# A change to a kernel

A Trainium2 kernel in raw Bass. Each change is traced through the code before it is run; then its result is given, and at the end why.

## The inputs

From the reference program:

~~~python
D_MODEL = 1024
BATCH = 1
SEQ = 1024
DEPTH = 1
MEM_LEN = 256
EPS = 1e-6
NEG = -1e30
MAX_POS_OFFSET = 4096
MLA_HEADS = 4
MLA_NOPE = 64
MLA_ROPE = 32
MLA_V = 64
MLA_Q_RANK = 192
MLA_KV_RANK = 128
MLA_OUT = MLA_HEADS * MLA_V
ROPE_THETA = 10000.0
LRU_WIDTH = 512
LRU_BLOCKS = 8
LRU_BLOCK = LRU_WIDTH // LRU_BLOCKS
CONV_W = 4
LRU_C = 8.0
DIFF_HEADS = 4
DIFF_DK = 32
DIFF_DV = 2 * DIFF_DK
DIFF_QK = DIFF_HEADS * 2 * DIFF_DK
DIFF_OUT = DIFF_HEADS * DIFF_DV
MIX_WIDTH = MLA_OUT + LRU_WIDTH + DIFF_OUT
IN_SPLITS = (
    MLA_Q_RANK,
    MLA_Q_RANK + MLA_KV_RANK,
    MLA_Q_RANK + MLA_KV_RANK + MLA_ROPE,
    MLA_Q_RANK + MLA_KV_RANK + MLA_ROPE + LRU_WIDTH,
    MLA_Q_RANK + MLA_KV_RANK + MLA_ROPE + 2 * LRU_WIDTH,
    MLA_Q_RANK + MLA_KV_RANK + MLA_ROPE + 2 * LRU_WIDTH + DIFF_QK,
    MLA_Q_RANK + MLA_KV_RANK + MLA_ROPE + 2 * LRU_WIDTH + 2 * DIFF_QK,
)
N_BUCKETS = 32
MAX_DIST = 128
CROSS_HEADS = 4
CROSS_DH = D_MODEL // CROSS_HEADS
~~~

The reference program's inputs, by name, type and shape:

~~~text
x: float32 [1, 1024, 1024]
mem: float32 [1, 256, 1024]
positions: int32 [1, 1024]
rel_bias: float32 [32, 4]
norm_mix: float32 [1, 1024]
w_in: float32 [1, 1024, 2144]
mla_q_norm: float32 [1, 192]
mla_w_uq: float32 [1, 192, 384]
mla_kv_norm: float32 [1, 128]
mla_w_ukv: float32 [1, 128, 512]
lru_conv_w: float32 [1, 4, 512]
lru_conv_b: float32 [1, 512]
lru_w_a: float32 [1, 8, 64, 64]
lru_b_a: float32 [1, 8, 64]
lru_w_x: float32 [1, 8, 64, 64]
lru_b_x: float32 [1, 8, 64]
lru_lambda: float32 [1, 512]
diff_lambda: float32 [1, 4, 32]
diff_norm: float32 [1, 64]
out_norm_mla: float32 [1, 256]
out_norm_lru: float32 [1, 512]
w_out: float32 [1, 1024, 1024]
norm_cross: float32 [1, 1024]
norm_mem: float32 [1, 1024]
w_cq: float32 [1, 1024, 1024]
w_ckv: float32 [1, 1024, 2048]
w_co: float32 [1, 1024, 1024]
norm_ffn: float32 [1, 1024]
peer_w_q: float32 [1, 1024, 1024]
peer_keys: float32 [1, 2, 128, 64]
peer_u: float32 [1, 16384, 1024]
peer_v: float32 [1, 16384, 1024]
norm_final: float32 [1024]
~~~

## The kernel

This version passes the check below. Parts that the changes do not touch are left out, as marked.

~~~python
import math
from contextlib import ExitStack
import concourse.bass as bass
import numpy as np
from concourse import mybir
F32 = mybir.dt.float32
I32 = mybir.dt.int32
U32 = mybir.dt.uint32
ALU = mybir.AluOpType
ACT = mybir.ActivationFunctionType
AX_X = mybir.AxisListType.X
P = 128
D = 1024
KT = D // P
SEQ = 1024
NB = SEQ // P
MEM = 256
# ... lines 18 to 20 left out
MLA_H, NOPE, ROPE, MLA_V = 4, 64, 32, 64
Q_RANK, KV_RANK = 192, 128
MLA_SCALE = 1.0 / math.sqrt(NOPE + ROPE)
ROPE_THETA = 10000.0
LRU_W, LRU_G, CONV_W = 512, 64, 4
# ... lines 26 to 32 left out
HEADS, NKEYS, TOPK = 8, 128, 16
EXPERTS = HEADS * TOPK
HALF = 512
W_RING = 7
G_RING = 8
STEP = 8
STEPS = EXPERTS // STEP
# ... lines 40 to 45 left out
_COLS = [("mix", KT), ("cross", KT), ("mem", KT), ("ffn", KT), ("qn", 2), ("kvn", 1), ("yn", KT), ("conv_w", CONV_W * LT),
         ("conv_b", LT), ("gate_b", 2 * LT), ("lam", LT), ("freq", 1), ("sign", 1)]
COL, N_COLS = {}, 0
# ... lines 49 to 60 left out
ROUND = 1.5 * 2.0 ** 23
PIECES = [("norm_mix", 1.5), ("project_0", 3.9), ("project_1", 5.9), ("project_2", 4.2), ("latents", 0.9),
          ("project_3", 4.2), ("project_4", 2.4), ("mla_up", 1.5), ("conv", 0.8), ("gates", 2.8), ("recur", 2.1),
# ... lines 64 to 70 stand in the diff
def sum_index(j):
    return j - j // SHARE
def spans():
    total, done, out = sum(n for _, n in PIECES), 0, []
    for name, n in PIECES:
# ... lines 76 to 86 stand in the diff
SUM_SLOTS = G_RING - G_RING // SHARE
FIRST = EXPERTS // 2
EARLY = G_RING
END = EXPERTS + SUM_LAG
def program(nc, x, wstream, columns, w_uq, w_ukv, w_gates, keys_t, ffn_gain, final_gain, mem, positions, pos_cols,
            rel_bias, diff_lambda, peer_u, peer_v, out):
    with ExitStack() as ctx:
# ... lines 94 to 101 left out
        w_ring = sb("w_ring", [P, W_RING, HALF])
        ident = sb("ident", [P, P])
# ... lines 104 to 116 left out
        x_next = sb("x_next", [P, D])
        x_cur = sb("x_cur", [P, D])
        h_cur = sb("h_cur", [P, D])
        xs = sb("xs", [P, D])
        hT = sb("hT", [P, KT, P])
        e0 = sb("e0", [P, D])
        e1 = sb("e1", [P, D])
        pT = sb("pT", [P, KT, P])
        bias_t = sb("bias_t", [P, 2, SEQ])
        x_in = bias_t[:, 1, :]
        feat_a = sb("feat_a", [P, KT * P])
# ... lines 128 to 132 left out
        small = sb("small", [P, 128])
# ... lines 134 to 173 left out
        ahead = rows[:, 13, :]
# ... lines 175 to 184 left out
        ps_t = [pb("ps_t0", 512), pb("ps_t1", 512)]
# ... lines 186 to 191 left out
        w_landed = [sem(f"w_landed{i}") for i in range(W_RING)]
# ... lines 193 to 205 left out
        handed = sem("handed")
        squared, scaled, turned, hT_made = sem("squared"), sem("scaled"), sem("turned"), sem("hT_made")
# ... lines 208 to 221 left out
        k_ps, k_out = sem("key_ps"), sem("key_out")
        g_arg, g_exp = sem("g_arg"), sem("g_exp")
        x_copied, gain_landed = sem("x_copied"), sem("gain_landed")
        x_handed, ids_handed, v_ids_handed = sem("x_handed"), sem("ids_handed"), sem("v_ids_handed")
# ... lines 226 to 230 left out
        fin_sum, fin_sq, fin_made, fin_stored = sem("fin_sum"), sem("fin_sq"), sem("fin_made"), sem("fin_stored")
        class Steps:
            def __init__(self, semaphore):
                self.sem, self.origin, self.n = semaphore, 0, 0
            def start(self, origin):
                self.origin, self.n = origin, 0
# ... lines 237 to 241 left out
            def run(self, eng, ins):
                self.note(ins)
                self.settle(eng)
        def ge(eng, semaphore, value):
            if isinstance(value, int) and value <= 0:
                return
            eng.wait_ge(semaphore, value)
# ... lines 249 to 252 left out
        def place(b, i):
            if isinstance(b, int) and b == 0 and i < IN_SLICES:
                return i
            return b * BLOCK_SLICES + (MEM_SLICES + i)
        def products(b, i):
            return i if isinstance(b, int) and b == 0 and i <= IN_SLICES else b * BLOCK_SLICES + (MEM_SLICES + i)
        def slot_of(n):
            return (n - MEM_SLICES) % W_RING
# ... lines 261 to 269 stand in the diff
                if self.bp is not None:
                    for p in range(self.at, r):
                        self.position(self.bp, p)
                elif self.opening is not None:
                    for p in range(self.at, r):
                        self.opening(p)
                self.at = max(self.at, r)
            def part(self, share):
                self.to(int(self.first + share * (self.last - self.first)))
# ... lines 279 to 284 stand in the diff
        def counter(eng, name):
# ... lines 286 to 291 stand in the diff
        def wait_more(eng, semaphore, waited, n):
            eng.wait_ge(semaphore, eng.snap(waited) + n)
            eng.reg_add(waited, waited, n)
        block = ctx.enter_context(nc.Block())
        @block.sync
        def _(sp):
            def load_w(i, n):
                slot = slot_of(n) if isinstance(n, int) else (i - MEM_SLICES) % W_RING
                ge(sp, w_used, n - W_RING + 1)
                sp.dma_start(w_ring[:, slot, :], wstream[i]).then_inc(w_landed[slot], 16)
            sp.dma_start(cols[:, :], columns).then_inc(cols_in, 16)
            sp.dma_start(x_in[:, :], x[0:P, :]).then_inc(x_landed, 16)
            sp.dma_start(table[:, :], rel_bias.partition_broadcast(P)).then_inc(rows_in, 16)
            sp.dma_start(g_cur[:, 0:4 * DK], diff_lambda.partition_broadcast(P)).then_inc(rows_in, 16)
            for i in range(W_RING):
# ... lines 307 to 330 left out
            def store_rows():
# ... lines 332 to 337 left out
                with sp.Else():
                    for reg, value in ((row_at, P), (col_at, 0), (row_step, P), (col_step, 0)):
                        sp.reg_mov(reg, value)
                    with sp.Fori(0, NB) as b:
# ... lines 342 to 344 left out
                            sp.dma_start(bias_rows[h, bass.ds(b * P + P, P), 0:SEQ], rows[:, h, :]).then_inc(pre["stored"], 16)
                    sp.wait_ge(pre["stored"], 16 * (NB + 1) * (DIFF_H + 1))
# ... lines 347 to 353 stand in the diff
                at, left = sp.snap(row_at, min_val=0, max_val=SEQ), sp.snap(col_at, min_val=0, max_val=SEQ)
                sp.wait_ge(ones_made, 1)
                if turn == 1:
                    sp.wait_ge(x_copied, b + 1)
                else:
                    ge(sp, bias_used, b * (DIFF_H + 1) + max(turn - 1, 0))
                sp.dma_start(bias_t[:, turn % 2, :], bias_rows[h, bass.ds(at, P), bass.ds(left, SEQ)]).then_inc(bias_landed[turn % 2], 16)
                if h == DIFF_H - 1:
# ... lines 362 to 369 stand in the diff
            def load_rope(b):
                sp.wait_ge(ones_made, 1)
                ge(sp, q_rope, b)
                ge(sp, k_rope, b)
                sp.dma_start(rope_t[NOPE:NOPE + ROPE, :, :],
                             rope_d[:, :, bass.ds(b * P, P)].rearrange("c r t -> r c t")).then_inc(rope_landed, 16)
            per_tile = 2
            w_at = {"project_0": (0, 3), "project_1": (3, 7), "project_2": (7, 11), "project_3": (11, 15),
                    "project_4": (15, 17), "mix_out": (17, 25), "cross_q": (25, 33), "cross_out": (33, 41),
# ... lines 379 to 393 stand in the diff
                    store_rows()
                    load_bias(b, DIFF_H)
                    load_bias(b, 0)
# ... lines 397 to 403 stand in the diff
                    load_w(i, IN_SLICES + i)
                elif MEM_SLICES <= i < MEM_SLICES + W_RING:
# ... lines 406 to 412 stand in the diff
                sp.wait_ge(ones_made, 1)
                sp.wait_ge(ids_handed, 2 * b + 2)
                sp.dma_start(e1[:, :], final_gain.partition_broadcast(P)).then_inc(gain_landed, 16)
# ... lines 416 to 423 stand in the diff
        def _(pool):
            pool.memset(ident[:, :], 0.0).then_inc(pool_step, 1)
# ... lines 426 to 428 left out
            pool.affine_select(out=ident[:, :], in_=ident[:, :], compare_op=ALU.not_equal, fill=1.0, base=0,
# ... lines 430 to 486 left out
            with pool.Else():
# ... lines 488 to 501 left out
                pool.wait_ge(pre["steps"], 1)
                pool.wait_ge(pre["curve_ps"], 1)
                pool.iota(ahead.bitcast(I32), [[1, SEQ]], base=0, channel_multiplier=-1).then_inc(ahead_made, 1)
                pool.wait_ge(ahead_made, 1)
                pool.tensor_copy(ahead, ahead.bitcast(I32)).then_inc(ahead_made, 1)
# ... lines 507 to 540 left out
        def _(pe):
# ... lines 542 to 545 left out
            def block_slice(b, i):
# ... lines 547 to 552 left out
                pe.wait_ge(w_landed[slot], 16 * (BLOCK_SLICES // W_RING) * b + 16 * (ahead_of + i // W_RING + 1))
# ... lines 554 to 559 left out
            def turn_mem():
                for t in range(MT):
                    pe.wait_ge(pre["xs"], t + 1)
                    for k in range(KT):
                        ins = pe.transpose((ps_sum, ps_s)[t][:, k * P:(k + 1) * P], mem_x[t][:, k * P:(k + 1) * P], ident[:, :])
                    ins.then_inc(pre["turned"], 1)
            def mem_piece(i):
                if i == 0:
                    pe.wait_ge(pre["memT"], 2 * MT)
                if i < 2 * KT:
# ... lines 570 to 573 left out
                    at = (f // 2) % 2 * HALF + (f % 2) * MEM
                    for k in range(4):
                        kt = 4 * half + k
                        ins = pe.matmul(ps_sum[:, at:at + MEM], w[:, k, :], mem_t[:, kt, :], start=(kt == 0), stop=(kt == KT - 1))
# ... lines 578 to 586 left out
            def opening(p):
                if MEM_AT <= p < MEM_AT + MEM_SLICES:
                    mem_piece(p - MEM_AT)
# ... lines 590 to 598 stand in the diff
                    w = block_slice(b, 2 * i + half).rearrange("p (k c) -> p k c", k=4)
                    for k in range(4):
                        kt = 4 * half + k
                        ins = pe.matmul(dst, w[:, k, :], hT[:, kt, :], start=(kt == 0), stop=(kt == KT - 1))
                    ins.then_inc(w_used, 1)
            def project(b, g, first, n):
                if g == 0:
                    pe.wait_ge(hT_made, 6 * b + 2)
                if g >= 2:
                    pe.wait_ge(proj_out[g - 2], b + 1)
                for i in range(n):
                    pace.part(i / n)
                    dst = ps_p[g % 2][:, i * P:(i + 1) * P]
                    if g < 4:
                        col_tile(b, first + i, dst)
                    else:
                        for half in range(2):
                            w = block_slice(b, 2 * (first + i) + half).rearrange("p (k c) -> p k c", k=4)
                            for k in range(4):
                                kt = 4 * half + k
                                ins = pe.matmul(dst, hT[:, kt, :], w[:, k, :], start=(kt == 0), stop=(kt == KT - 1))
                            ins.then_inc(w_used, 1)
            def latents(b):
                pe.wait_ge(lat_sq, b + 1)
                sq = pT
                pe.matmul(ps_t[0][:, 0:P], ones[:, :], sq[:, 0, :], start=True, stop=False)
                pe.matmul(ps_t[0][:, 0:P], ones[0:64, :], sq[0:64, 1, :], start=False, stop=True)
                pe.matmul(ps_t[0][:, P:2 * P], ones[:, :], sq[:, 2, :], start=True, stop=True).then_inc(lat_sum, 1)
            def mla_up(b):
# ... lines 628 to 639 left out
                pe.matmul(ps_t[1][:, 0:MLA_H * MLA_V], latent_n[:, 2, :], wukv[:, 1, :], start=True, stop=True).then_inc(up_v, 1)
            def gates(b):
# ... lines 642 to 720 left out
            def mix_out(b):
# ... lines 722 to 755 left out
            def peer_scores(b):
                pe.wait_ge(q_out, 4 * b + 4)
                for g in range(2):
# ... lines 759 to 764 left out
                    ins.then_inc(k_ps, 1)
            front = {
                "norm_mix": lambda b: turn_x(b, 0), "latents": latents, "mla_up": mla_up, "gates": gates, "recur": recur,
                "join": join, "mix_out": mix_out, "norm_cross": lambda b: turn_x(b, 1),
                "cross_q": lambda b: queries(b, 0, 25), "cross_scores": cross_scores, "cross_mix": cross_mix,
                "cross_out": cross_out, "norm_ffn": lambda b: turn_x(b, 2), "peer_q": lambda b: queries(b, 1, 41),
                "peer_scores": peer_scores,
# ... lines 772 to 777 stand in the diff
            def add_row(bp, p):
                j = p - SUM_LAG
                if j >= 0 and not on_vector(j):
                    n = sum_index(j)
                    pe.wait_ge(diag_made, bp * SUM_ROWS + n + 1)
                    pe.wait_ge(v_landed[j % G_RING], bp * (16 * EXPERTS // G_RING) + 16 * (j // G_RING + 1))
                    if j == 0:
                        ge(pe, fin_sum, bp)
# ... lines 786 to 792 left out
            def first_project():
                project(0, 0, 0, 3)
                curves()
            def second_project():
                project(0, 1, 3, 4)
                turn_mem()
            def first_up():
                pe.wait_ge(consts_in, 80)
                pe.wait_ge(pre["curve"], DIFF_H)
                mla_up(0)
# ... lines 803 to 815 stand in the diff
        @block.scalar
        def _(act):
            def copy(dst, src, scale=1.0):
                return act.activation(dst, src, ACT.Copy, scale=scale)
# ... lines 820 to 829 stand in the diff
                    if t:
                        act.wait_ge(pre["square"], t)
                    act.activation(pT[:, :, :].rearrange("p a b -> p (a b)"), mem_x[t][:, :], ACT.Square,
                                   accum_out=small[:, 122 + t:123 + t]).then_inc(pre["square"], 1)
            def out_curves():
                act.wait_ge(pre["curve_ps"], 1)
                for h in range(DIFF_H):
                    copy(curve[h][:, 0:near], bc(ps_t[1][:, h * P:h * P + 1], [P, near]))
                    copy(curve[h][:, near:SEQ], ps_t[1][:, h * P:(h + 1) * P]).then_inc(pre["curve"], 1)
            def early_exps():
                act.wait_ge(pre["abs"], 1)
                act.activation(small[:, 12:12 + LT], small[:, 8:8 + LT], ACT.Exp, scale=-1.0).then_inc(pre["exp"], 1)
                act.wait_ge(pre["lamsum"], 1)
                act.activation(lam_t[:, 2:4], lam_t[:, 0:2], ACT.Exp).then_inc(pre["lamexp"], 1)
            def spread_angles():
                act.wait_ge(cols_in, 16)
                at, own = slice(COL["freq"], COL["freq"] + 2), slice(NOPE, NOPE + ROPE)
                for a in (0, 1, 3):
                    copy(cols[a * ROPE:(a + 1) * ROPE, at], cols[own, at]).then_inc(pre["spread"], 1)
# ... lines 849 to 857 left out
            def opening(p):
# ... lines 859 to 869 left out
            def project_0(b):
                pace.part(1)
                act.wait_ge(w_used, products(b, 6))
                copy(latent.rearrange("p a t -> p (a t)"), ps_p[0][:, 0:3 * P])
                copy(k_swap[NOPE:NOPE + ROPE, :], ps_p[0][96:128, P:2 * P]).then_inc(proj_out[0], 1)
            def project_1(b):
                pace.part(1)
                act.wait_ge(w_used, products(b, 14))
                copy(q_diff.rearrange("p a t -> p (a t)"), ps_p[1][:, 0:2 * P], DIFF_SCALE)
                copy(k_diff[:, :, bass.ds(b * P, P)], ps_p[1][:, 2 * P:4 * P].rearrange("p (a t) -> p a t", a=2)).then_inc(proj_out[1], 1)
            def project_2(b):
                pace.part(1)
                act.wait_ge(w_used, products(b, 22))
                copy(conv_in[:, :, CONV_W - 1:], ps_p[0][:, :].rearrange("p (a t) -> p a t", a=LT)).then_inc(proj_out[2], 1)
# ... lines 884 to 889 stand in the diff
                act.wait_ge(w_used, products(b, 34))
                copy(v_diff[:, bass.ds(b, 1), :].rearrange("p a c -> p (a c)"), ps_p[0][:, 0:2 * P]).then_inc(proj_out[4], 1)
            def mla_up(b):
                act.wait_ge(up_q, b + 1)
                copy(e1[NOPE:NOPE + ROPE, 0:512], ps_p[1][96:128, :]).then_inc(q_swap, 1)
# ... lines 895 to 898 left out
                copy(v_mla[:, bass.ds(b, 1), :].rearrange("p a c -> p (a c)"), ps_t[1][:, 0:MLA_H * MLA_V]).then_inc(kv_out, 1)
            def gates(b):
                pace.part(0.1)
                act.wait_ge(q_rope, b + 1)
                for a, dst in ((0, lru_t), (1, lru_i)):
                    act.wait_ge(gate_ps, 2 * b + a + 1)
                    for i in range(LT):
                        ins = act.activation(dst[:, i, :], ps_t[a][:, i * P:(i + 1) * P], ACT.Tanh,
# ... lines 907 to 918 left out
            def exp_scores(b, n, buf):
                act.wait_ge(s_max, 12 * b + n + 1)
                keys_n = key_tiles(b) * P
                act.activation(buf[:, 0:keys_n], buf[:, 0:keys_n], ACT.Exp, bias=small[:, 32 + n:33 + n],
                               accum_out=small[:, 48 + n:49 + n]).then_inc(s_exp, 1)
            def out_pT(b, m):
                n = key_tiles(b) // 2
                for g in range(2):
                    act.wait_ge(p_turned, 16 * b + (2 * m + g + 1))
                    copy(pT[:, n * g:n * g + n, :].rearrange("p a t -> p (a t)"), ps_t[g][:, 0:n * P]).then_inc(pT_made, 1)
# ... lines 929 to 939 left out
            def queries(b, n):
                for g in range(2):
                    pace.part((g + 1) / 2)
                    act.wait_ge(w_used, products(b, (50, 82)[n] + 8 * (g + 1)))
                    copy(feat_a[:, g * 512:(g + 1) * 512], ps_p[g][:, :], CROSS_SCALE if n == 0 else 1.0).then_inc(q_out, 1)
            def cross_scores(b):
                act.wait_ge(c_max, b + 1)
                for h in range(CROSS_H):
                    ins = act.activation(e0[:, h * MEM:(h + 1) * MEM], ps_s[:, h * MEM:(h + 1) * MEM], ACT.Exp,
                                         bias=small[:, 64 + h:65 + h], accum_out=small[:, 68 + h:69 + h])
                ins.then_inc(c_exp, 1)
            def cross_mix(b):
                pace.part(0.6)
                for g in range(2):
                    act.wait_ge(c_turned, 2 * b + g + 1)
                    copy(pT[:, 4 * g:4 * g + 4, :].rearrange("p a t -> p (a t)"), ps_t[g][:, :]).then_inc(c_pT, 1)
# ... lines 956 to 959 left out
            def peer_scores(b):
                for g in range(2):
                    act.wait_ge(k_ps, 2 * b + g + 1)
                    copy((e0, e1)[g][:, :], ps_s[:, :]).then_inc(k_out, 1)
# ... lines 964 to 967 left out
            front = {
                "norm_mix": lambda b: square_x(b, 0), "project_0": project_0, "project_1": project_1, "project_2": project_2,
                "project_3": project_3, "project_4": project_4, "mla_up": mla_up, "gates": gates,
# ... lines 971 to 976 stand in the diff
                front[f"diff_{h}"] = lambda b, h=h: diff(b, h)
            def position(bp, p):
                if p % STEP == STEP - 1 and p < EXPERTS:
                    s = p // STEP
                    act.wait_ge(u_used, bp * EXPERTS + (G_RING + (s + 1) * STEP))
                    act.activation(acts[:, s * STEP:(s + 1) * STEP], dots[:, s * STEP:(s + 1) * STEP], ACT.Gelu).then_inc(acts_made, 1)
                j = p - DIAG_LAG
                if 0 <= j < EXPERTS and not on_vector(j):
                    n = sum_index(j)
                    if j % STEP == 0:
                        act.wait_ge(coef_made, bp * STEPS + (j // STEP + 1))
                    act.wait_ge(v_used, bp * SUM_ROWS + (n + SUM_SLOTS - 3))
                    act.activation(diag[:, n % 4, :], ident[:, :], ACT.Copy, scale=coef[:, j:j + 1]).then_inc(diag_made, 1)
            def finish(bp):
                act.wait_ge(fin_sum, bp + 1)
                act.activation(e0[:, :], x_cur[:, :], ACT.Square, accum_out=out_stat[:, 0:1]).then_inc(fin_sq, 1)
                act.wait_ge(ones_made, 1)
                act.wait_ge(fin_made, bp + 1)
                act.dma_start(out[bass.ds(bp * P, P), :], x_cur[:, :]).then_inc(fin_stored, 16)
            def first_norm():
                square_x(0, 0)
                spread_angles()
                square_mem()
            def first_project():
                project_0(0)
                out_curves()
            def second_project():
                project_1(0)
                rope_sines()
# ... lines 1006 to 1018 stand in the diff
            pace.to(END)
            finish(NB - 1)
        @block.vector
        def _(dve):
            steps = Steps(dve_step)
            scores_waited, keys_waited, top_waited = (counter(dve, n) for n in ("scores_waited", "keys_waited", "top_waited"))
            def run(ins):
                steps.run(dve, ins)
            def rsqrt(y, v, t, step=run):
                step(dve.tensor_scalar(t.bitcast(I32), v.bitcast(I32), 1, None, ALU.logical_shift_right))
                step(dve.tensor_scalar(y.bitcast(I32), t.bitcast(I32), -1.0, float(0x5F3759DF), ALU.mult, ALU.add))
                for _ in range(3):
                    step(dve.scalar_tensor_tensor(t, y, -0.5, y, ALU.mult, ALU.mult))
                    step(dve.tensor_tensor(t, t, v, ALU.mult))
                    step(dve.scalar_tensor_tensor(y, t, 1.5, y, ALU.add, ALU.mult))
            prep = Steps(prep_step)
            lam4, neg4, e4, s4, q4, r4 = (small[:, 8 + LT * i:8 + LT * (i + 1)] for i in (0, 2, 1, 3, 4, 5))
# ... lines 1036 to 1044 left out
            def buckets():
# ... lines 1046 to 1056 left out
                for h in range(DIFF_H):
                    dve.tensor_scalar(on_diag[:, h, :], ident[:, :], by_away[:, h:h + 1], None, ALU.mult).then_inc(pre["on_diag"], 1)
            def scale_mem():
                for t in range(MT):
# ... lines 1061 to 1063 left out
                    dve.tensor_scalar(mem_x[t][:, :], mem_x[t][:, :], small[:, 125:126], None, ALU.mult).then_inc(pre["xs"], 1)
                    dve.wait_ge(pre["xs"], t + 1)
# ... lines 1066 to 1072 left out
            def positions_read():
# ... lines 1074 to 1097 left out
                prepare(dve.tensor_copy(flag[:, :], small[:, 127:128]))
                dve.nop().then_inc(pre["flag"], 1)
            def lambdas():
                dl, out_scratch = g_cur[:, 0:4 * DK], e1
# ... lines 1102 to 1106 left out
                dve.tensor_tensor(steps_t[:, :], table[:, DIFF_H:], table[:, 0:(BUCKETS - 1) * DIFF_H], ALU.subtract)\
                   .then_inc(pre["steps"], 1)
                dve.wait_ge(pre["lamsum"], 1)
            def decays():
# ... lines 1111 to 1121 left out
                prepare(dve.tensor_scalar(lru_c[:, 0:LT], r4, -4.0, None, ALU.mult))
                prepare(dve.tensor_scalar(lru_c[:, LT:2 * LT], r4, 4.0, None, ALU.mult))
                dve.wait_ge(pre["lamexp"], 1)
# ... lines 1125 to 1142 stand in the diff
                    dve.tensor_tensor(hT[:, 4 * g:4 * g + 4, :], ps_t[g][:, :].rearrange("p (a t) -> p a t", a=4),
                                      bc(col(gain, 4 * g, 4).unsqueeze(2), [P, 4, P]), ALU.mult).then_inc(hT_made, 1)
            def latents(b):
                dve.wait_ge(proj_out[0], b + 1)
                dve.tensor_tensor(pT[:, 0:3, :], latent, latent, ALU.mult).then_inc(lat_sq, 1)
                pace.part(0.7)
                dve.wait_ge(lat_sum, b + 1)
                steps.note(dve.tensor_scalar(pT[:, 3, :], ps_t[0][:, 0:P], 1.0 / Q_RANK, EPS, ALU.mult, ALU.add))
                run(dve.tensor_scalar(pT[:, 4, :], ps_t[0][:, P:2 * P], 1.0 / KV_RANK, EPS, ALU.mult, ALU.add))
                flat = pT[:, :, :].rearrange("p a t -> p (a t)")
                rsqrt(flat[:, 5 * P:7 * P], flat[:, 3 * P:5 * P], flat[:, 0:2 * P])
                dve.scalar_tensor_tensor(latent_n[:, 0, :], latent[:, 0, :], col("qn", 0), pT[:, 5, :], ALU.mult, ALU.mult)
                dve.scalar_tensor_tensor(latent_n[0:64, 1, :], latent[0:64, 1, :], col("qn", 1)[0:64, :], pT[0:64, 5, :],
                                         ALU.mult, ALU.mult)
                dve.scalar_tensor_tensor(latent_n[:, 2, :], latent[:, 2, :], col("kvn"), pT[:, 6, :], ALU.mult, ALU.mult)\
                   .then_inc(lat_n, 1)
            def mla_up(b):
                rr = slice(NOPE, NOPE + ROPE)
                dve.wait_ge(rope_landed, 16 * b + 16)
                steps.note(dve.tensor_tensor(pT[rr, 3, :], latent[rr, 1, :], rope_t[rr, 0, :], ALU.mult))
# ... lines 1163 to 1166 left out
                straight = e1[rr, 512:1024].rearrange("p (a t) -> p a t", a=MLA_H)
                swapped = e1[rr, 0:512].rearrange("p (a t) -> p a t", a=MLA_H)
# ... lines 1169 to 1174 left out
            def conv(b):
# ... lines 1176 to 1185 left out
            def gates(b):
# ... lines 1187 to 1213 left out
            def masked_max(b, n, buf, bias):
# ... lines 1215 to 1218 left out
                dve.tensor_scalar(small[:, 32 + n:33 + n], small[:, 16 + n:17 + n], -1.0, None, ALU.mult).then_inc(s_max, 1)
# ... lines 1220 to 1246 left out
            def join(b):
# ... lines 1248 to 1262 left out
                dve.tensor_tensor(o, o, bc(small[:, 96:100].unsqueeze(2), [P, DIFF_H, DV]), ALU.mult).then_inc(y_made, 1)
# ... lines 1264 to 1269 left out
            def add_out(b, first):
                for n in range(2):
                    pace.part((n + 1) / 2)
                    dve.wait_ge(w_used, products(b, first + KT * (n + 1)))
                    dve.tensor_tensor(x_next[:, n * 512:(n + 1) * 512], x_next[:, n * 512:(n + 1) * 512],
                                      ps_s[:, n * 512:(n + 1) * 512], ALU.add).then_inc(out_added, 1)
            def cross_scores(b):
                dve.wait_ge(c_ps, b + 1)
                run(dve.tensor_reduce(small[:, 60:64], ps_s[:, :].rearrange("p (h m) -> p h m", h=CROSS_H), AX_X, ALU.max))
                dve.tensor_scalar(small[:, 64:68], small[:, 60:64], -1.0, None, ALU.mult).then_inc(c_max, 1)
# ... lines 1280 to 1287 left out
            def top16(values, indices, sources, share0, share1):
                n = len(sources)
                for first in (0, 8):
# ... lines 1291 to 1293 left out
                    for v, s in zip(values, sources):
                        dve.max(v[:, first:first + 8], s).then_inc(top_step, 1)
                    part(1)
                    wait_more(dve, top_step, top_waited, n)
                    for v, i, s in zip(values, indices, sources):
                        dve.max_index(i[:, first:first + 8], v[:, first:first + 8], s).then_inc(top_step, 1)
                        if first == 0:
                            dve.match_replace(s, v[:, 0:8], s, -3.0e38).then_inc(top_step, 1)
                    wait_more(dve, top_step, top_waited, 2 * n if first == 0 else n)
            def top(b, g):
                pace.part(0.2)
                wait_more(dve, k_out, keys_waited, 1)
                at = range(8 * g, 8 * g + 8)
                top16([top_v[:, a, :] for a in at], [top_i[:, a, :] for a in at],
                      [(e0, e1)[g][:, k * NKEYS:(k + 1) * NKEYS] for k in range(8)], 0.2, 1.0)
            def choose(b, g):
# ... lines 1310 to 1326 left out
                steps.note(dve.tensor_scalar(pick_i[:, 0, c4], flat_i, 4, None, ALU.logical_shift_right))
# ... lines 1328 to 1344 left out
                run(dve.tensor_reduce(small[:, 106:106 + HEADS], g3, AX_X, ALU.add))
                run(dve.reciprocal(small[:, 114:114 + HEADS], small[:, 106:106 + HEADS]))
                run(dve.tensor_tensor(g3, g3, bc(small[:, 114:114 + HEADS].unsqueeze(2), [P, HEADS, TOPK]), ALU.mult))
            def hand_first_ids(b):
                dve.tensor_copy(ids_u[:, 0:FIRST], ids_next[:, 0:FIRST]).then_inc(ids_handed, 1)
            def hand_ids(b):
                if isinstance(b, int):
                    dve.wait_ge(consts_in, 80)
                dve.wait_ge(u_used, b * EXPERTS + G_RING)
                dve.tensor_copy(ids_u[:, FIRST:], ids_next[:, FIRST:]).then_inc(ids_handed, 1)
                dve.tensor_tensor(h_cur[:, :], xs[:, :], ffn_row[:, :], ALU.mult).then_inc(handed, 1)
                dve.wait_ge(handed, b + 1)
            def hand_over(b):
                dve.wait_ge(v_used, b * SUM_ROWS + SUM_SLOTS)
                dve.tensor_copy(ids_v[:, :], ids_next[:, :]).then_inc(v_ids_handed, 1)
                ge(dve, coef_made, b * STEPS)
                steps.note(dve.tensor_copy(g_cur[:, :], g_next[:, :]))
                ge(dve, fin_stored, 16 * b)
                dve.tensor_copy(x_cur[:, :], x_next[:, :]).then_inc(x_handed, 1)
                dve.wait_ge(x_handed, b + 1)
# ... lines 1365 to 1371 stand in the diff
                "choose_0": lambda b: choose(b, 0), "choose_1": lambda b: choose(b, 1),
            }
            for h in range(4):
                front[f"mla_{h}"] = lambda b, h=h: mla(b, h)
                front[f"diff_{h}"] = lambda b, h=h: diff(b, h)
            def multiply_row(bp, p):
                dve.wait_ge(u_landed[p % G_RING], bp * (16 * EXPERTS // G_RING) + 16 * (p // G_RING + 1))
                row = u_rows[:, p % G_RING, :]
                dve.tensor_tensor_reduce(row, row, h_cur[:, :], 1.0, 0.0, ALU.mult, ALU.add, dots[:, p:p + 1]).then_inc(u_used, 1)
            def position(bp, p):
                if EARLY <= p < EXPERTS:
                    multiply_row(bp, p)
                if EXPERTS <= p < EXPERTS + EARLY and not isinstance(bp, int):
                    multiply_row(bp + 1, p - EXPERTS)
                j = p - SUM_LAG
                if j >= 0 and on_vector(j):
                    dve.wait_ge(v_landed[j % G_RING], bp * (16 * EXPERTS // G_RING) + 16 * (j // G_RING + 1))
                    dve.wait_ge(v_added, bp * (EXPERTS // SHARE) + (j + G_RING) // SHARE)
                    dve.wait_ge(coef_made, bp * STEPS + (j // STEP + 1))
# ... lines 1391 to 1393 left out
                if done >= STEP and done % STEP == 0 and done <= EXPERTS:
                    s = done // STEP - 1
                    dve.wait_ge(acts_made, bp * STEPS + s + 1)
                    a = slice(s * STEP, (s + 1) * STEP)
                    dve.tensor_tensor(coef[:, a], g_cur[:, a], acts[:, a], ALU.mult).then_inc(coef_made, 1)
            def finish(bp):
                dve.wait_ge(v_used, bp * SUM_ROWS + (SUM_ROWS + SUM_SLOTS))
                dve.wait_ge(v_added, bp * (EXPERTS // SHARE) + (EXPERTS + G_RING) // SHARE)
                dve.tensor_tensor(x_cur[:, :], x_cur[:, :], ps_sum[:, :], ALU.add).then_inc(fin_sum, 1)
                dve.wait_ge(fin_sq, bp + 1)
                run(dve.tensor_scalar(out_stat[:, 1:2], out_stat[:, 0:1], 1.0 / D, EPS, ALU.mult, ALU.add))
                rsqrt(out_stat[:, 2:3], out_stat[:, 1:2], out_stat[:, 3:4])
                dve.wait_ge(gain_landed, 16 * bp + (0 if isinstance(bp, int) else 16))
                dve.scalar_tensor_tensor(x_cur[:, :], x_cur[:, :], out_stat[:, 2:3], e1[:, :], ALU.mult, ALU.mult)\
                   .then_inc(fin_made, 1)
            dve.nop().then_inc(u_used, G_RING)
            dve.nop().then_inc(v_added, G_RING // SHARE)
            def first_latents():
# ... lines 1412 to 1415 left out
                lambdas()
                latents(0)
# ... lines 1418 to 1443 stand in the diff
           lru_w_a, lru_b_a, lru_w_x, lru_b_x, lru_lambda, diff_lambda, diff_norm, out_norm_mla, out_norm_lru, w_out,
           norm_cross, norm_mem, w_cq, w_ckv, w_co, norm_ffn, peer_w_q, peer_keys, peer_u, peer_v, norm_final):
# ... lines 1446 to 1456 left out
    at = np.cumsum([0, Q_RANK, KV_RANK, ROPE, LRU_W, LRU_W, 256, 256, 256])
    c_q, c_kv, k_r, x_l, g_l, q_d, k_d, v_d = (w[:, at[i]:at[i + 1]] for i in range(8))
# ... lines 1459 to 1466 left out
    for name, a in (("mix", norm_mix), ("cross", norm_cross), ("mem", norm_mem), ("ffn", norm_ffn), ("kvn", mla_kv_norm),
# ... lines 1468 to 1493 left out
    ins = {
        "x": A(x)[0], "wstream": wstream, "columns": columns, "w_uq": w_uq, "w_ukv": w_ukv, "w_gates": w_gates, "keys_t": keys_t,
        "ffn_gain": A(norm_ffn)[0], "final_gain": A(norm_final), "mem": A(mem)[0], "positions": A(positions)[0],
        "pos_cols": A(positions)[0].reshape(NB, P).T,
        "rel_bias": A(rel_bias).reshape(-1), "diff_lambda": A(diff_lambda)[0].reshape(-1), "peer_u": A(peer_u)[0],
        "peer_v": A(peer_v)[0],
    }
    ins = {k: np.ascontiguousarray(v) for k, v in ins.items()}
# ... lines 1502 to 1507 left out
~~~

## The check

Each version is built for the chip and then run in the instruction-level simulator with its race detector on. The run must end, and the outputs must be finite and agree with the reference within bounds. A version can fail by a data race, a semaphore race, a deadlock, NaN or inf, wrong values, a read of memory that it has not written, or a refusal by the build. The simulator fills memory that was never written with NaN and refuses most reads of bytes that still belong to an earlier tile.

## Change 1, to the kernel above

~~~diff
--- before.py
+++ after.py
@@ -64,7 +64,10 @@
           ("mla_0", 3.8), ("mla_1", 3.4), ("mla_2", 2.6), ("mla_3", 2.4), ("diff_0", 3.9), ("diff_1", 4.4),
           ("diff_2", 4.5), ("diff_3", 4.4), ("join", 1.4), ("mix_out", 8.9), ("norm_cross", 1.5), ("cross_q", 8.5),
           ("cross_scores", 0.8), ("cross_mix", 1.5), ("cross_out", 8.9), ("norm_ffn", 1.5), ("peer_q", 8.5),
-          ("peer_scores", 1.5), ("top_0", 3.9), ("choose_0", 7.5), ("top_1", 5.0), ("choose_1", 9.0)]
+          ("next_square", 0), ("peer_scores", 1.5), ("top_0", 3.9), ("next_norm", 0), ("next_0", 0), ("next_1", 0),
+          ("next_2", 0), ("choose_0", 7.5), ("next_3", 0), ("next_4", 0), ("top_1", 5.0), ("choose_1", 9.0)]
+FIRST_STAGES = ["norm_mix"] + [f"project_{g}" for g in range(5)]
+NEXT_STAGES = ["next_square", "next_norm"] + [f"next_{g}" for g in range(5)]
 FRONT_END = EXPERTS
 def on_vector(j):
     return j % SHARE == SHARE - 1
@@ -76,11 +79,12 @@
         out.append((name, FRONT_END * done / total, FRONT_END * (done + n) / total))
         done += n
     return out
+TENSOR_STOPS = VECTOR_STOPS = SCALAR_STOPS = None
 MEM_AT = 24
-LOOPS = [(1, 4, 4), (4, 6, 6), (6, NB, NB)]
+LOOPS = [(1, 4, 4), (4, 6, 6), (6, NB - 1, NB), (NB - 1, NB, NB)]
 GATE_LAG = 1
 DIAG_LAG = STEP + 2
-SUM_LAG = STEP + 3
+SUM_LAG = STEP + 5
 GATHER_LAG = STEP + 4
 SHARE = 8
 SUM_ROWS = EXPERTS - EXPERTS // SHARE
@@ -261,9 +265,10 @@
         def landings(n):
             return sum(1 for m in range(n + 1) if slot_of(m) == slot_of(n))
         class Pace:
-            def __init__(self, position, opening=None):
-                self.position, self.opening, self.at, self.bp = position, opening, 0, None
+            def __init__(self, position, opening=None, stops=None):
+                self.position, self.opening, self.stops, self.at, self.bp = position, opening, stops, 0, None
                 self.first = self.last = 0
+                self.ahead = iter(())
             def start(self, bp):
                 self.at, self.bp = 0, bp
             def to(self, r):
@@ -279,6 +284,8 @@
             def run(self, front, b):
                 for name, self.first, self.last in spans():
                     if name in front:
+                        if self.bp is not None:
+                            self.ahead = iter(())
                         self.part(0)
                         front[name](b)
                 self.to(FRONT_END)
@@ -286,6 +293,8 @@
             reg = eng.alloc_register(name)
             eng.reg_mov(reg, 0)
             return reg
+        def stages(front, last=False):
+            return {n: f for n, f in front.items() if n not in FIRST_STAGES and not (last and n in NEXT_STAGES)}
         wide = [NB]
         def key_tiles(b):
             return 2 if isinstance(b, int) else wide[0]
@@ -347,7 +356,7 @@
                 sp.nop()
             def front_loads(b, c0, c1):
                 for i in range(c0, c1):
-                    if not isinstance(b, int) or i >= W_RING:
+                    if not (isinstance(b, int) and b == 0 and i < W_RING):
                         load_w(MEM_SLICES + i, place(b, i))
             def load_bias(b, h):
                 turn = (h + 1) % (DIFF_H + 1)
@@ -362,8 +371,6 @@
                     sp.reg_add(row_at, row_at, row_step)
                     sp.reg_sub(col_at, col_at, col_step)
             def load_x(b):
-                if isinstance(b, int):
-                    return
                 sp.wait_ge(ones_made, 1)
                 ge(sp, bias_used, b * (DIFF_H + 1) - 1)
                 sp.dma_start(x_in[:, :], x[bass.ds(b * P, P), :]).then_inc(x_landed, 16)
@@ -379,15 +386,19 @@
                     "peer_q": (41, 49)}
             ahead_slices = W_RING
             front = {n: (lambda b, r=r: front_loads(b, per_tile * r[0], per_tile * r[1])) for n, r in w_at.items()}
-            front["norm_mix"] = load_x
+            for g in range(5):
+                front[f"next_{g}"] = lambda b, g=g: front[f"project_{g}"](b + 1)
+            def cross_q(b):
+                load_x(b + 1)
+                front_loads(b, per_tile * 25, per_tile * 33)
             def project_3(b):
                 front_loads(b, per_tile * 11, per_tile * 15)
-                if isinstance(b, int):
+                if isinstance(b, int) and b == 0:
                     store_rope()
                 load_rope(b)
             def project_4(b):
                 front_loads(b, per_tile * 15, per_tile * 17)
-                if isinstance(b, int):
+                if isinstance(b, int) and b == 0:
                     for i in range(W_RING):
                         load_w(i, IN_SLICES + i)
                     store_curves()
@@ -397,7 +408,6 @@
                     return
                 load_bias(b, DIFF_H)
                 front_loads(b, per_tile * 17, per_tile * 17 + ahead_slices)
-                load_bias(b, 0)
             def opening(p):
                 i = p - MEM_AT + W_RING
                 if W_RING <= i < MEM_SLICES:
@@ -406,7 +416,7 @@
                     front_loads(0, IN_SLICES + (i - MEM_SLICES), IN_SLICES + (i - MEM_SLICES) + 1)
             def mix_out(b):
                 front_loads(b, per_tile * 17 + ahead_slices, per_tile * 25)
-            front["project_3"], front["project_4"], front["mix_out"] = project_3, project_4, mix_out
+            front["project_3"], front["project_4"], front["mix_out"], front["cross_q"] = project_3, project_4, mix_out, cross_q
             for h in range(1, DIFF_H):
                 front[f"diff_{h - 1}"] = lambda b, h=h: load_bias(b, h)
             def load_gain(b):
@@ -416,8 +426,13 @@
             pace = Pace(None, opening)
             pace.run(front, 0)
             pace = Pace(None)
-            with sp.Fori(1, NB) as b:
-                pace.run(front, b)
+            front["latents"] = lambda b: load_bias(b, 0)
+            with sp.Fori(1, NB - 1) as b:
+                pace.run(stages(front), b)
+                load_gain(b)
+            front["cross_q"] = lambda b: front_loads(b, per_tile * 25, per_tile * 33)
+            with sp.Fori(NB - 1, NB) as b:
+                pace.run(stages(front, last=True), b)
                 load_gain(b)
             sp.wait_ge(fin_stored, 16 * NB)
         @block.gpsimd
@@ -590,9 +605,10 @@
             def turn_x(b, n):
                 pace.part(0.6)
                 pe.wait_ge(scaled, 3 * b + n + 1)
+                src = xs if n else feat_a
                 for g in range(2):
                     for k in range(4):
-                        ins = pe.transpose(ps_t[g][:, k * P:(k + 1) * P], xs[:, (4 * g + k) * P:(4 * g + k + 1) * P], ident[:, :])
+                        ins = pe.transpose(ps_t[g][:, k * P:(k + 1) * P], src[:, (4 * g + k) * P:(4 * g + k + 1) * P], ident[:, :])
                     ins.then_inc(turned, 1)
             def col_tile(b, i, dst):
                 for half in range(2):
@@ -772,6 +788,8 @@
             }
             for g, (first, n) in enumerate([(0, 3), (3, 4), (7, 4), (11, 4), (15, 2)]):
                 front[f"project_{g}"] = lambda b, g=g, first=first, n=n: project(b, g, first, n)
+                front[f"next_{g}"] = lambda b, g=g, first=first, n=n: project(b + 1, g, first, n)
+            front["next_norm"] = lambda b: turn_x(b + 1, 0)
             for h in range(4):
                 front[f"mla_{h}"] = lambda b, h=h: mla(b, h)
                 front[f"diff_{h}"] = lambda b, h=h: diff(b, h)
@@ -803,13 +821,13 @@
             def first_mla():
                 pe.wait_ge(cleared, 6)
                 mla(0, 0)
-            pace = Pace(add_row, opening)
+            pace = Pace(add_row, opening, TENSOR_STOPS)
             pace.run(front | {"project_0": lambda b: first_project(), "project_1": lambda b: second_project(),
                               "mla_up": lambda b: first_up(), "mla_0": lambda b: first_mla()}, 0)
             for first, last, wide[0] in LOOPS:
                 with pe.Fori(first, last) as b:
                     pace.start(b - 1)
-                    pace.run(front, b)
+                    pace.run(stages(front, last=first == NB - 1), b)
                     pace.to(END)
             pace.start(NB - 1)
             pace.to(END)
@@ -820,10 +838,9 @@
             def square_x(b, n):
                 if n == 0:
                     act.wait_ge(x_landed, 16 * b + 16)
-                    ge(act, handed, b)
                 else:
                     act.wait_ge(out_added, 4 * b + 2 * n)
-                act.activation(xs[:, :], (x_in if n == 0 else x_next)[:, :], ACT.Square, accum_out=small[:, n:n + 1]).then_inc(squared, 1)
+                act.activation((xs if n else e1)[:, :], (x_next if n else x_in)[:, :], ACT.Square, accum_out=small[:, n:n + 1]).then_inc(squared, 1)
             def square_mem():
                 for t in range(MT):
                     act.wait_ge(mem_in, 16 * MT)
@@ -884,6 +901,7 @@
             def project_3(b):
                 pace.part(1)
                 act.wait_ge(w_used, products(b, 30))
+                ge(act, handed, b)
                 act.activation(gelu_g.rearrange("p a t -> p (a t)"), ps_p[1][:, :], ACT.Gelu).then_inc(proj_out[3], 1)
             def project_4(b):
                 pace.part(1)
@@ -971,6 +989,8 @@
                 "norm_cross": lambda b: square_x(b, 1), "cross_q": lambda b: queries(b, 0), "cross_scores": cross_scores,
                 "cross_mix": cross_mix, "norm_ffn": lambda b: square_x(b, 2), "peer_q": lambda b: queries(b, 1),
                 "peer_scores": peer_scores, "choose_1": choose,
+                "next_square": lambda b: square_x(b + 1, 0), "next_0": lambda b: project_0(b + 1),
+                "next_1": lambda b: project_1(b + 1), "next_2": lambda b: project_2(b + 1), "next_4": lambda b: project_4(b + 1),
             }
             for h in range(4):
                 front[f"mla_{h}"] = lambda b, h=h: mla(b, h)
@@ -1006,13 +1026,14 @@
             def first_exps():
                 early_exps()
                 project_4(0)
-            pace = Pace(position, opening)
+            pace = Pace(position, opening, SCALAR_STOPS)
             pace.run(front | {"norm_mix": lambda b: first_norm(), "project_0": lambda b: first_project(),
                               "project_1": lambda b: second_project(), "project_4": lambda b: first_exps()}, 0)
+            front["latents"] = project_3
             for first, last, wide[0] in LOOPS:
                 with act.Fori(first, last) as b:
                     pace.start(b - 1)
-                    pace.run(front, b)
+                    pace.run(stages(front, last=first == NB - 1), b)
                     pace.to(END)
                     finish(b - 1)
             pace.start(NB - 1)
@@ -1125,18 +1146,35 @@
                 prepare(dve.tensor_tensor(lam_t[:, 4:5], lam_t[:, 3:4], lam_t[:, 2:3], ALU.subtract))
                 prepare(dve.tensor_scalar(lam_t[:, 5:6], lam_t[:, 4:5], LAM_INIT, None, ALU.subtract))
                 dve.nop().then_inc(pre["decays"], 1)
-            def scale_x(b, n):
+            def root_x(b, n, at):
                 pace.part(0.3)
                 dve.wait_ge(squared, 3 * b + n + 1)
                 run(dve.tensor_scalar(small[:, 4:5], small[:, n:n + 1], 1.0 / D, EPS, ALU.mult, ALU.add))
-                rsqrt(small[:, 5:6], small[:, 4:5], small[:, 6:7])
+                rsqrt(small[:, at:at + 1], small[:, 4:5], small[:, 6:7])
+            def copy_x(b):
+                dve.tensor_copy(x_next[:, :], x_in[:, :]).then_inc(x_copied, 1)
+            def scale_x(b, n, at):
                 if n == 0:
-                    dve.tensor_scalar(xs[:, :], x_in[:, :], small[:, 5:6], None, ALU.mult).then_inc(scaled, 1)
-                    dve.tensor_copy(x_next[:, :], x_in[:, :]).then_inc(x_copied, 1)
+                    ge(dve, k_ps, 2 * b)
+                    dve.tensor_scalar(feat_a[:, :], x_in[:, :], small[:, at:at + 1], None, ALU.mult).then_inc(scaled, 1)
                 else:
-                    dve.tensor_scalar(xs[:, :], x_next[:, :], small[:, 5:6], None, ALU.mult).then_inc(scaled, 1)
+                    dve.tensor_scalar(xs[:, :], x_next[:, :], small[:, at:at + 1], None, ALU.mult).then_inc(scaled, 1)
             def norm(b, n, gain):
-                scale_x(b, n)
+                root_x(b, n, 5)
+                scale_x(b, n, 5)
+                gain_x(b, n, gain)
+            def first_norm():
+                root_x(0, 0, 7)
+                scale_x(0, 0, 7)
+                copy_x(0)
+                gain_x(0, 0, "mix")
+            def next_norm(b):
+                scale_x(b, 0, 7)
+                gain_x(b, 0, "mix")
+            def later_latents(b):
+                copy_x(b)
+                latents(b)
+            def gain_x(b, n, gain):
                 pace.part(0.7)
                 for g in range(2):
                     dve.wait_ge(turned, 6 * b + 2 * n + g + 1)
@@ -1365,7 +1403,8 @@
                 dve.wait_ge(v_ids_handed, b + 1)
                 steps.settle(dve)
             front = {
-                "norm_mix": lambda b: norm(b, 0, "mix"), "latents": latents, "mla_up": mla_up, "conv": conv, "gates": gates,
+                "norm_mix": lambda b: first_norm(), "latents": later_latents, "mla_up": mla_up, "conv": conv, "gates": gates,
+                "next_square": lambda b: root_x(b + 1, 0, 7), "next_norm": lambda b: next_norm(b + 1),
                 "recur": recur, "join": join, "mix_out": lambda b: add_out(b, 34), "norm_cross": lambda b: norm(b, 1, "cross"),
                 "cross_scores": cross_scores, "cross_mix": cross_mix, "cross_out": lambda b: add_out(b, 66),
                 "norm_ffn": lambda b: norm(b, 2, "ffn"), "top_0": lambda b: top(b, 0), "top_1": lambda b: top(b, 1),
@@ -1418,26 +1457,26 @@
                 decays()
                 dve.wait_ge(cleared, 2)
             first_columns()
-            pace = Pace(position)
+            pace = Pace(position, None, VECTOR_STOPS)
             pace.run(front | {"latents": lambda b: first_latents()}, 0)
             hand_ids(0)
             for p in range(EARLY):
                 multiply_row(0, p)
             hand_over(0)
-            first_steps = steps.n
-            finish_steps = 12
+            first_steps, norm_steps, finish_steps = steps.n, 12, 12
+            block_steps = first_steps - norm_steps + finish_steps
             for first, last, wide[0] in LOOPS:
                 with dve.Fori(first, last) as b:
-                    steps.start(b * (first_steps + finish_steps) - finish_steps)
+                    steps.start(b * block_steps + (first_steps - block_steps))
                     pace.start(b - 1)
-                    pace.run(front, b)
+                    pace.run(stages(front, last=first == NB - 1), b)
                     hand_ids(b)
                     pace.to(END)
                     finish(b - 1)
                     hand_over(b)
-                    assert steps.n == first_steps + finish_steps, (steps.n, first_steps)
+                    assert steps.n == block_steps - norm_steps * (first == NB - 1), (steps.n, block_steps)
             pace.start(NB - 1)
-            steps.start(NB * first_steps + (NB - 1) * finish_steps)
+            steps.start(first_steps + (NB - 1) * block_steps - norm_steps)
             pace.to(END)
             finish(NB - 1)
 def kernel(x, mem, positions, rel_bias, norm_mix, w_in, mla_q_norm, mla_w_uq, mla_kv_norm, mla_w_ukv, lru_conv_w, lru_conv_b,
~~~

### Trace

1. Hunks in order.
   - `PIECES` gains zero-length `next_*` entries, with two stage lists.
   - `LOOPS` splits off the last block, and `SUM_LAG` goes from 11 to 13.
   - `Pace` gains the fields `stops` and `ahead`. `stages()` filters the front.
   - SP: `front_loads` and `project_3/4` test `b == 0`. `load_x(b + 1)` moves to `cross_q`. `load_bias(b, 0)` moves to `latents`. The loop is split.
   - PE: `turn_x` reads `feat_a` for n=0, and `next_*` entries are added.
   - ACT: the n=0 square writes `e1`. `project_3` waits on `handed` and runs in `latents`.
   - DVE: `scale_x` is split. The n=0 result goes to `feat_a`, the root to `small[:, 7:8]`, and `copy_x` is delayed. Step origins are recomputed.

2. Can block b+1 take the wrong weight slot? `next_g` at b=0 passes the integer 1. `place(1, i)` fails the `b == 0` test and gives BLOCK_SLICES + MEM_SLICES + i. `peer_q` ends at index 49 with `per_tile = 2`, so a block has 98 slices. 98 % 7 = 0, so `slot_of` gives i % 7, as a register b does. `ge(sp, w_used, n - W_RING + 1)` guards reuse. `products(1, i)` has the same test. The integer branch of `block_slice` is left out.

3. Bias and x share `bias_t[:, 1, :]`. The five turns of a block use slots 0,1,0,1,0. `load_x(b + 1)` waits `bias_used` 5(b+1)-1 = 5b+4, which is after turn 3, the last slot-1 user. For b=0 that is 4 and for b=6 it is 34. Turn 0 of b+1, now in `next_4`, waits 5(b+1), so turn 4 has left slot 0. Turn 1 waits `x_copied` b+2, incremented by `copy_x(b+1)` in `later_latents`. The load order stays DIFF_H,0,1,2,3, so the row registers advance as before. Block 0 keeps `load_bias(b, 0)` in its own branch. The last loop has no `load_x`, and block 7's was issued in block 6. The x count is 8 loads, matching `16 * b + 16`.

4. Does SP stall before the gain load? `load_gain(b)` follows `next_4`, whose last weight (slice 40) waits for slice 33 of block b+1, consumed by PE in `next_4`. PE there waits `proj_out[2]` b+2, from ACT `next_2`, earlier on ACT. DVE's `finish(b-1)` then gets its gain after `hand_ids(b)`. No cycle.

5. `feat_a`: ACT `queries` writes it for `peer_q` and PE `peer_scores` reads it. DVE overwrites it only after `ge(dve, k_ps, 2 * b)` with b+1, that is 2b+2, both groups. PE reads it after `scaled` 3(b+1)+1. The ACT write in `cross_q(b+1)` is behind `w_used` from matmuls issued after those transposes, and the Trainium skill's TensorE page says matmuls complete in program order. Closed for the printed users.

6. `e1`: is the next square ordered against `peer_scores`' copy into `e1`, also on ACT? `square_mem` waits for its own earlier square before rewriting `pT`, so same-engine writes need thought. Between square and copy stand the `e0` copy with `k_out` and the wait on `k_ps` 2b+2. Both groups pass through the one `ps_s`, so PE's second group must follow the first copy; that wait lies in the left-out lines. Through it the second `k_ps` follows a copy that stands behind the square on ACT, and the skill calls ACT's queue strict FIFO. Earlier `e1` readers in block b lie behind `out_added` 4b+4, which ACT awaited for `norm_ffn`. The gain load comes after `hand_ids(b)`, past the top-k reads.

7. Counts. `squared` runs 3b+1, 3b+2, 3b+3, then 3(b+1)+1. `turned` and `hT_made` likewise run to 6b+6 and then 6(b+1)+1. A root takes 1+2+9 = 12 steps, and so does `finish`. Block 0 now holds two n=0 roots, and a middle block one. Origin at b=1 is `first_steps`; at b=7 it is `first_steps` + 6 `block_steps`; the final origin is `first_steps` + 7 `block_steps` - 12. All agree with the assert.

8. `copy_x(b)` rewrites `x_next` after `hand_over(b-1)` read it, closed by `dve.wait_ge(x_handed, b + 1)` there. It reads `x_in` after DVE has waited `squared`, which follows `x_landed`. `small[:, 7:8]` survives from `next_square` to `next_norm`, while later norms use column 5.

9. PSUM. `next_0` writes `ps_p[0]` after PE awaited `q_out` 4b+4, so the query copies are done. `next_norm` writes `ps_t` after `norm_ffn`'s `hT_made` was needed by `peer_q`. `next_2` and `next_4` wait `proj_out[0]` and `[2]`; `next_3` waits `[1]`. ACT now empties `ps_p[1]` (`project_3`) after `ps_p[0]` (`project_4`). PE `mla_up` reuses `ps_p[1]`; whether it waits `proj_out[3]` or only `[4]` is left out. The latter would now be a race. This stays open.

10. Aliases of `latent`, `q_diff` and `gelu_g` are left out. The wait `ge(act, handed, b)` moves to `project_3`, and `handed` is incremented when `xs` has been read into `h_cur`. At b=1 it needs 1, already given by `hand_ids(0)`.

11. `SUM_LAG` = 13: can `diag` lock? ACT makes row j at p=j+10 and needs sums through n-4. For j%8 in 4..6 that is j-4, at PE position j+9; otherwise j-5, at j+8. So ACT position q needs PE through q-1. The pieces total 128, so one unit is one position. `cross_mix` on ACT at share 0.6: 80.7+0.9 = 81.6, positions through 80. Position 80 is j=70, needs row 66 at PE position 79, and PE's `part(0)` goes through 79. Closed, with no slack by PE's `part(0)` alone. `gates` at 0.1: 25.58, same floor as PE's 25. The shares inside `mla` and `diff` are left out.

12. The new tail: PE reaches the end of `top_0` before waiting `scaled`, ACT runs to the same place for `next_0`, and DVE runs there too for `next_norm`. At `next_3` PE runs its rows before waiting `proj_out[1]`, and ACT runs to that place before `next_4`. Neither needs a later item of the other. `END` = 141 covers row 127 at p=140.

13. Last weighing. No printed line shows a fault. The riskiest new access is the early `feat_a` overwrite, closed by `ge(dve, k_ps, 2 * b)`. What remains is `mla_up`'s unseen wait, ranked first, and the thin diagonal slack inside `mla` and `diff`. The forecast is a pass, with a race as the next candidate.

Verdict before the run: it passes the check (chance of passing: 66 in 100).

### Result

The version failed with a data race.

~~~text
RaceCondition: Single-core race (core 0)
READ(e1) without proper synchronization with prior op WRITE(e1) that updates gain_landed to 96, but this READ only waited on gain_landed >= 80. The prior op is SDMA packets on HWDGE queue of SP (qSPDynamicHW) engines 0,1,2,3,4,5,6,7,8,9,10,11,12,13,14,15 (#841 on engine 0).
Prior Instruction I-1102 :  SP DMACopy wait:S[ids_handed]>=R[SP_tmp_1099] out=[dt.float32@e1_set:[[1024, 128], [1, 1024]]] in=[dt.float32@in_final_gain_set:[[0, 128], [1, 1024]]] queue=qSPDynamicHW mode=Copy oob_is_err=True cce_op=AluOpType.bypass single_packet=False ant_dge_precooked=True  update:S[gain_landed]+=16
Current Instruction I-21210 : DVE TensorScalarPtr wait:S[gain_landed]>=80 out=[dt.float32@x_cur_set:[[1024, 128], [1, 1024]]] in=[dt.float32@x_cur_set:[[1024, 128], [1, 1024]], dt.float32@out_stat_set+2:[[8, 128], [1, 1]], dt.float32@e1_set:[[1024, 128], [1, 1024]]] op0=AluOpType.mult reverse0=False op1=AluOpType.mult reverse1=False apply_transpose=False is_tensor_scalar_addr=False is_scalar_tensor_tensor=True is_tensor_tensor_scan=False negate_second_output=False  update:S[fin_made]++1
~~~

## Trying a fix

The DVE read is the `e1` multiply in `finish`. Its wait is the immediate 80; SP's gain write carries `gain_landed` to 96. Load b lands 16b, so 96 is block 6, and `finish(5)` needs 16*5+16. 80 is 16*5+0: the branch for an integer `bp`. Likely a one-trip `Fori` yields a constant, and the change split (6, NB) into (6, NB - 1) and (NB - 1, NB), both one-trip. The same test misleads `key_tiles` (2 instead of 8) and DVE `position`, which skips the eight early rows of blocks 6 and 7. A repair can keep the block number a register value on PE, ACT and DVE, as in every longer loop. Doing so at the three loops also covers likely tests in left-out lines. SP's printed tests already compare with 0.

~~~diff
--- before.py
+++ after.py
@@ -294,4 +294,10 @@
             eng.reg_mov(reg, 0)
             return reg
+        def held(eng, b, first, last):
+            if last - first > 1:
+                return b
+            reg = counter(eng, f"block_{first}")
+            eng.reg_add(reg, reg, first)
+            return eng.snap(reg, min_val=first - 1, max_val=first)
         def stages(front, last=False):
             return {n: f for n, f in front.items() if n not in FIRST_STAGES and not (last and n in NEXT_STAGES)}
@@ -827,4 +833,5 @@
             for first, last, wide[0] in LOOPS:
                 with pe.Fori(first, last) as b:
+                    b = held(pe, b, first, last)
                     pace.start(b - 1)
                     pace.run(stages(front, last=first == NB - 1), b)
@@ -1033,4 +1040,5 @@
             for first, last, wide[0] in LOOPS:
                 with act.Fori(first, last) as b:
+                    b = held(act, b, first, last)
                     pace.start(b - 1)
                     pace.run(stages(front, last=first == NB - 1), b)
@@ -1468,4 +1476,5 @@
             for first, last, wide[0] in LOOPS:
                 with dve.Fori(first, last) as b:
+                    b = held(dve, b, first, last)
                     steps.start(b * block_steps + (first_steps - block_steps))
                     pace.start(b - 1)
~~~

With a register value, `finish(5)` waits 96 and `finish(6)` 112, the eight early rows return, and `key_tiles` gives 8. The bound above is the true block, so `b + 1` stays inside the tensors. New risks are one register per short loop, a register name clash between engines, and a snapped value that behaves unlike a loop value. A fault in `mla_up`'s unseen wait or in the last block could still show. A pass is somewhat likelier than not. Chance of passing: 62 in 100.

The patched version ran through, but was refused by a rule of the check.

~~~text
negative_wait: it waits on a semaphore against a negative constant, or a register that may be negative, for which a chip waits for ever: leave such a wait out: ['Activation_tmp_15828', 'Activation_tmp_15834', 'Activation_tmp_15839', 'Activation_tmp_15843', 'Activation_tmp_15847', 'Activation_tmp_15851', 'Activation_tmp_15855', 'Activation_tmp_15859', 'Activa
loaded_wait: it waits on a semaphore against a value that is loaded from memory and that nothing bounds; a chip waits for ever on a negative one: load it with value_load(min_val=, max_val=), which asserts them, or wait against max(value, 0): ['Activation_tmp_15828', 'Activation_tmp_15834', 'Activation_tmp_15839', 'Activation_tmp_15843', 'Activation_tmp_15847', 'Activation_tmp_15851', 'Activation_tmp_15855', 'Activation_tmp_15859', 'Activa
~~~

### A second try, on top of the first

The run ended without a race: the first cause holds, and its patch fell short in how it carried the number. The new message names ACT's temporaries, cut off in the list. `held` fills a register with `reg_mov` and `reg_add`; the `min_val` given to `snap` likely does not bound it for this rule. Waits computed from b or `b - 1`, such as `squared`'s neighbours `x_landed`, `u_used` and `coef_made`, may then count as negative. A repair can leave the bare loop value, which makes these waits positive constants, and make the tests tell block 0, or the final `bp` NB - 1, from a mere integer. Three printed tests need it: `key_tiles`, DVE `position` and `finish`. In `hand_ids` the extra `consts_in` wait for 80 is already met. Left-out tests likely follow `key_tiles`, `place` or `ge`.

~~~diff
--- before.py
+++ after.py
@@ -294,15 +294,9 @@
             eng.reg_mov(reg, 0)
             return reg
-        def held(eng, b, first, last):
-            if last - first > 1:
-                return b
-            reg = counter(eng, f"block_{first}")
-            eng.reg_add(reg, reg, first)
-            return eng.snap(reg, min_val=first - 1, max_val=first)
         def stages(front, last=False):
             return {n: f for n, f in front.items() if n not in FIRST_STAGES and not (last and n in NEXT_STAGES)}
         wide = [NB]
         def key_tiles(b):
-            return 2 if isinstance(b, int) else wide[0]
+            return 2 if isinstance(b, int) and b == 0 else wide[0]
         def wait_more(eng, semaphore, waited, n):
             eng.wait_ge(semaphore, eng.snap(waited) + n)
@@ -833,5 +827,4 @@
             for first, last, wide[0] in LOOPS:
                 with pe.Fori(first, last) as b:
-                    b = held(pe, b, first, last)
                     pace.start(b - 1)
                     pace.run(stages(front, last=first == NB - 1), b)
@@ -1040,5 +1033,4 @@
             for first, last, wide[0] in LOOPS:
                 with act.Fori(first, last) as b:
-                    b = held(act, b, first, last)
                     pace.start(b - 1)
                     pace.run(stages(front, last=first == NB - 1), b)
@@ -1429,5 +1421,5 @@
                 if EARLY <= p < EXPERTS:
                     multiply_row(bp, p)
-                if EXPERTS <= p < EXPERTS + EARLY and not isinstance(bp, int):
+                if EXPERTS <= p < EXPERTS + EARLY and not (isinstance(bp, int) and bp == NB - 1):
                     multiply_row(bp + 1, p - EXPERTS)
                 j = p - SUM_LAG
@@ -1451,5 +1443,5 @@
                 run(dve.tensor_scalar(out_stat[:, 1:2], out_stat[:, 0:1], 1.0 / D, EPS, ALU.mult, ALU.add))
                 rsqrt(out_stat[:, 2:3], out_stat[:, 1:2], out_stat[:, 3:4])
-                dve.wait_ge(gain_landed, 16 * bp + (0 if isinstance(bp, int) else 16))
+                dve.wait_ge(gain_landed, 16 * bp + (0 if isinstance(bp, int) and bp == NB - 1 else 16))
                 dve.scalar_tensor_tensor(x_cur[:, :], x_cur[:, :], out_stat[:, 2:3], e1[:, :], ALU.mult, ALU.mult)\
                    .then_inc(fin_made, 1)
@@ -1476,5 +1468,4 @@
             for first, last, wide[0] in LOOPS:
                 with dve.Fori(first, last) as b:
-                    b = held(dve, b, first, last)
                     steps.start(b * block_steps + (first_steps - block_steps))
                     pace.start(b - 1)
~~~

`finish(5)` waits 96, `finish(6)` and the last `finish` 112, which equals seven loads. Early rows run for every `bp` below 7, so `u_used` meets block 7's `hand_ids`. `key_tiles` gives 8 in both short loops. No register wait is added, so the refusal should go. The risk is a left-out `isinstance` test that treats blocks 6 and 7 as block 0 and yields wrong values. The first run passed much of block 6 without a hang, which favours a pass. Chance of passing: 70 in 100.

The patched version passed the check.

The pass bears out the integer-branch cause. The second try rested on left-out lines, and the pass shows only that no test in them misreads blocks 6 and 7 in a way that the check finds. The patched version was not run on a chip. The patch cures the fault and gives up nothing of the change. No run tested the `key_tiles` and `position` hunks alone. "SP's printed tests already compare with 0" is too wide: `slot_of(n) if isinstance(n, int)` goes by type, harmlessly for block 7, since there both branches give the same slot.

## Why change 1 failed

The deciding rule comes from the code's integer tests and the first message: an integer block number stands for block 0, and an integer `bp` for the closing `finish(NB - 1)`, whose gain is the seventh and last load. The passing kernel was protected by its last loop, (6, NB, NB), which makes two trips.

The refusal after the first try has its own rule, which its message states: a wait against a register that may be negative is not allowed, since a chip waits for ever on a negative value.

The Trainium skill's DMA page says data has landed only at the full semaphore increment, so a chip could multiply by whatever `e1` held before the gain arrived.

The trace in hindsight. Step 4 went wrong: "DVE's `finish(b-1)` then gets its gain after `hand_ids(b)`" assumed that the wait matched, without evaluating `gain_landed`. Step 7 recounted other semaphores and left this one out.

Step 2 examined the integer 1 that `next_g` passes, but no step asked whether a one-trip loop passes an integer, although `LOOPS` now holds two of them. Tabulating `isinstance(..., int)` in `key_tiles`, `position`, `hand_ids` and `finish` for b = 6 and 7 would have shown the short threshold, the shortened key range and the skipped early rows. Without block 6's early rows, `u_used` could not reach the 904 that `hand_ids(7)` waits for.

Past position 127, step 12 checked only that `END` covers the last sum, and it missed those skipped rows. The last step's "No printed line shows a fault" is therefore false.

The doubts ranked there, over `mla_up` and the diagonal slack, are untouched by the repair, and the patched version passed with them.

To carry over. When a change splits a hardware loop into one-trip loops, evaluate every `isinstance(b, int)` branch for those blocks, both as integer and as register. Recompute each semaphore threshold that depends on it.
